# A change to a kernel

A Trainium2 kernel in Tile for eight cores. Each change is traced through the code before it is run; then its result is given, and at the end why.

## The inputs

From the reference program:

~~~python
D_MODEL = 1024
BATCH = 1
SEQ = 512
DEPTH = 1
MIX_WIDTH = 512
RG_BLOCKS = 8
RG_BLOCK = MIX_WIDTH // RG_BLOCKS
RG_C = 8.0
CONV_WIDTH = 4
SB_HEADS = 8
SB_HEAD_DIM = MIX_WIDTH // SB_HEADS
Q_BLOCK = 128
HG_HEADS = 4
HG_KEY_DIM = MIX_WIDTH // HG_HEADS
HG_VAL_DIM = MIX_WIDTH // HG_HEADS
HG_CHUNK = 64
D_FF = 4 * D_MODEL
N_BRANCH = 3
N_NORMS = 4
EPS = 1e-6
LB_FLOOR = 1e-30
IN_WIDTHS = (MIX_WIDTH,) * 8 + (D_MODEL,) * 3
D_IN = 8 * MIX_WIDTH + 3 * D_MODEL
kernel_name = "hybrid_rglru_stickbreak_hgrn2_trunk"
_drawn_inputs = setup_float32
def setup_float32(seed: int = 0) -> dict:
    key = jax.random.key(0)
    ks = jax.random.split(key, 20)
    f32 = jnp.float32
    nrm = lambda k, s: jax.random.normal(k, s, f32)
    x = nrm(ks[0], (BATCH, SEQ, D_MODEL))
    ln_gains = 1.0 + 0.02 * nrm(ks[1], (DEPTH, N_NORMS, D_MODEL))
    w_in = nrm(ks[2], (DEPTH, D_MODEL, D_IN)) * D_MODEL ** -0.5
    conv_w = nrm(ks[3], (DEPTH, CONV_WIDTH, MIX_WIDTH)) * CONV_WIDTH ** -0.5
    conv_b = 0.01 * nrm(ks[4], (DEPTH, MIX_WIDTH))
    rg_w_a = nrm(ks[5], (DEPTH, RG_BLOCKS, RG_BLOCK, RG_BLOCK)) * RG_BLOCK ** -0.5
    rg_b_a = 0.01 * nrm(ks[6], (DEPTH, MIX_WIDTH))
    rg_w_x = nrm(ks[7], (DEPTH, RG_BLOCKS, RG_BLOCK, RG_BLOCK)) * RG_BLOCK ** -0.5
    rg_b_x = 0.01 * nrm(ks[8], (DEPTH, MIX_WIDTH))
    u = jax.random.uniform(ks[9], (DEPTH, MIX_WIDTH), f32, minval=0.9, maxval=0.999)
    p = u ** (1.0 / RG_C)
    rg_lambda = jnp.log(p) - jnp.log1p(-p)
    lb_logits = 0.1 * nrm(ks[10], (DEPTH, MIX_WIDTH))
    hgrn_norm = 1.0 + 0.02 * nrm(ks[11], (DEPTH, HG_VAL_DIM))
    w_branch = nrm(ks[12], (DEPTH, N_BRANCH, MIX_WIDTH, D_MODEL)) * MIX_WIDTH ** -0.5
    w_out = nrm(ks[13], (DEPTH, D_MODEL, D_MODEL)) * D_MODEL ** -0.5
    w_up = nrm(ks[14], (DEPTH, D_MODEL, D_FF)) * D_MODEL ** -0.5
    w_down = nrm(ks[15], (DEPTH, D_FF, D_MODEL)) * D_FF ** -0.5
    return {"x": x, "ln_gains": ln_gains, "w_in": w_in, "conv_w": conv_w, "conv_b": conv_b,
            "rg_w_a": rg_w_a, "rg_b_a": rg_b_a, "rg_w_x": rg_w_x, "rg_b_x": rg_b_x,
            "rg_lambda": rg_lambda, "lb_logits": lb_logits, "hgrn_norm": hgrn_norm,
            "w_branch": w_branch, "w_out": w_out, "w_up": w_up, "w_down": w_down}
def setup_float32(seed=0):
    import zlib
    import numpy as np
    out = dict(_drawn_inputs(seed))
    spreads = {}
    factors = {}
    for name, (base, spread) in spreads.items():
        noise = np.random.default_rng([zlib.crc32(name.encode()), seed]).standard_normal(out[name].shape)
        drawn = base * np.exp(spread * noise) if base else spread * noise
        out[name] = __import__('jax').numpy.asarray(drawn.astype(out[name].dtype))
    for name, factor in factors.items():
        out[name] = (out[name] * factor).astype(out[name].dtype)
    return out
def setup_inputs():
    return {k: jnp.asarray(v).astype(jnp.bfloat16) for k, v in setup_float32(0).items()}
~~~

## The kernel

This version passes the check below. Lines that stand in the diff are not repeated here, as marked.

~~~python
import math
from concourse import mybir
import concourse.bass as bass
from concourse.masks import make_identity
bf = mybir.dt.bfloat16
f32 = mybir.dt.float32
AF = mybir.ActivationFunctionType
ALU = mybir.AluOpType
G8 = [list(range(8))]
ALLC = ("core_a", "core_b", "hbm")
def input_shard_spec():
    return {
        "w_up": (None, None, ALLC),
        "w_down": (None, ALLC, None),
        "conv_w": (None, None, ALLC),
        "conv_b": (None, ALLC),
        "rg_w_a": (None, ALLC, None, None),
        "rg_w_x": (None, ALLC, None, None),
        "rg_b_a": (None, ALLC),
        "rg_b_x": (None, ALLC),
        "rg_lambda": (None, ALLC),
        "hgrn_norm": (None, "hbm"),
    }
def kernel(tc, ins, outs):
    nc = tc.nc
    out = outs[0]
    ds = bass.ds
    V, S, P, T = nc.vector, nc.scalar, nc.gpsimd, nc.tensor
    x = ins["x"][0]
    w_in = ins["w_in"][0]
    with tc.sbuf_pool(name="sb", bufs=1) as sb, tc.psum_pool(name="ps", bufs=6) as pp, \
            tc.psum_pool(name="acc", bufs=1) as pa, \
            tc.manual_schedule(engines={mybir.EngineType.PE, mybir.EngineType.Activation, mybir.EngineType.Pool}):
        def ps(shape, dt=f32):
            return pp.tile(shape, dt, name="bank")
# ... lines 36 to 42 stand in the diff
        win = sb.tile([128, 8, 1024], bf, name="win", tag="big16")
        head = pid // 2
        def wload(eng, c0, n, off):
            eng.dma_start(out=win[:, :, c0:c0 + n],
                          in_=w_in[:, ds(off, n)].rearrange("(k p) n -> p k n", p=128))
        g0 = sb.tile([128, 8], bf, name="g0")
        cw = sb.tile([64, 4], bf, name="cw")
        cb = sb.tile([128, 1], bf, name="cb")
        bax = sb.tile([128, 1], bf, name="bax")
# ... lines 52 to 59 stand in the diff
        wload(nc.sync, 384, 64, pid * 64 + 512)
        wload(nc.sync, 448, 64, pid * 64 + 1024)
        wload(nc.sync, 512, 64, pid * 64)
        wload(nc.sync, 576, 64, pid * 64 + 3584)
        wload(nc.sync, 640, 384, pid * 384 + 4096)
        with nc.allow_non_contiguous_dma(reason="small per-channel vectors"):
            nc.sync.dma_start(out=cw[:], in_=ins["conv_w"][0].rearrange("k p -> p k"))
            for h in range(2):
                nc.sync.dma_start(out=cb[h * 64:(h + 1) * 64, :], in_=ins["conv_b"][0].rearrange("(p o) -> p o", o=1))
            nc.sync.dma_start(out=bax[0:64, :], in_=ins["rg_b_a"][0].rearrange("(p o) -> p o", o=1))
            nc.sync.dma_start(out=bax[64:128, :], in_=ins["rg_b_x"][0].rearrange("(p o) -> p o", o=1))
            nc.sync.dma_start(out=hgn[64:128, :], in_=ins["hgrn_norm"][0].rearrange("(p o) -> p o", o=1))
        nc.sync.dma_start(out=wax[:, 0:64], in_=ins["rg_w_a"][0, 0])
        nc.sync.dma_start(out=wax[:, 64:128], in_=ins["rg_w_x"][0, 0])
        wb = sb.tile([128, 3, 4, 1024], bf, name="wb", tag="big24")
        for br in range(3):
            nc.sync.dma_start(out=wb[:, br], in_=ins["w_branch"][0, br].rearrange("(j p) n -> p j n", p=128))
# ... lines 77 to 87 stand in the diff
        nc.sync.dma_start(out=wd[:], in_=ins["w_down"][0].rearrange("(k p) n -> p k n", p=128))
        zerom = sb.tile([128, 512], bf, name="zerom")
        V.memset(zerom[:], 0.0)
        nhalf = sb.tile([128, 1], f32, name="nhalf")
        P.memset(nhalf[:], -0.5)
        ident = sb.tile([128, 128], bf, name="ident")
        make_identity(nc, ident[:])
        negm = sb.tile([128, 128], bf, name="negm")
        P.affine_select(out=negm[:], in_=zerom[:, 0:128], pattern=[[-1, 128]], compare_op=ALU.is_gt, fill=-1e30,
                        base=0, channel_multiplier=1)
        onesm = sb.tile([128, 128], bf, name="onesm")
        V.memset(onesm[:], 1.0)
        masks = sb.tile([128, 6, 128], bf, name="masks")
        V.memset(masks[:, 1:6, :], 0.0)
        A3 = sb.tile([128, 4, 128], bf, name="A3")
        V.memset(A3[:], 0.0)
        epst = sb.tile([128, 1], f32, name="epst")
        V.memset(epst[:], 1e-6)
        warm = ps([128, 512])
        for _ in range(22):
            T.matmul(warm[:], zerom[:, 0:128], zerom[:], start=True, stop=True)
        dsg = sb.tile([128, 1], f32, name="dsg")
        S.activation(out=dsg[:], in_=zerom[:, 0:1], func=AF.Exp)
        g0f = sb.tile([128, 8], f32, name="g0f")
        V.tensor_copy(out=g0f[:], in_=g0[:])
        hT = sb.tile([128, 8, 512], bf, name="hT", tag="big8")
        fps = ps([128, 512])
        qps = ps([128, 512])
        vi = sb.tile([128, 4, 128], bf, name="vi")
        vps = ps([128, 4, 128])
        def stats(b):
            junk = sb.tile([128, 1024], bf, name="junk", bufs=2)
            ssq = sb.tile([128, 1], f32, name=f"ssq{b}")
            S.activation(out=junk[:], in_=xb[b][:], func=AF.Square, accum_out=ssq[:])
            ms = sb.tile([128, 1], f32, name=f"ms{b}")
            V.tensor_scalar(out=ms[:], in0=ssq[:], scalar1=1.0 / 1024, scalar2=1e-6, op0=ALU.mult, op1=ALU.add)
            inv = sb.tile([128, 1], f32, name=f"inv{b}")
            P.tensor_tensor(out=inv[:], in0=ms[:], in1=nhalf[:], op=ALU.pow)
            return inv
        invs = [stats(b) for b in range(4)]
        def norm_block(b):
            xs = sb.tile([128, 1024], bf, name="xs", bufs=2)
            V.tensor_scalar(out=xs[:], in0=xb[b][:], scalar1=invs[b][:], scalar2=None, op0=ALU.mult)
            tp = ps([128, 8, 128], bf)
            for k in range(8):
                T.transpose(tp[:, k, :], xs[:, k * 128:(k + 1) * 128], ident[:])
            if b == 1:
                for k in range(8):
                    S.activation(out=hT[:, k, b * 128:(b + 1) * 128], in_=tp[:, k, :], func=AF.Copy,
                                 scale=g0f[:, k:k + 1])
            else:
                V.tensor_tensor(out=hT[:, :, b * 128:(b + 1) * 128], in0=tp[:],
                                in1=g0f[:, :, None].to_broadcast([128, 8, 128]), op=ALU.mult)
        def fq(b, pst, c0):
            t = slice(b * 128, (b + 1) * 128)
            for k in range(8):
                T.matmul(pst[:, t], win[:, k, c0:c0 + 128], hT[:, k, t], start=(k == 0), stop=(k == 7))
        def vv(b):
            t = slice(b * 128, (b + 1) * 128)
            for k in range(8):
                T.matmul(vps[:, b, :], hT[:, k, t], win[:, k, 256:384], start=(k == 0), stop=(k == 7))
        def proj(c0):
            p_ = ps([128, 512])
            for k in range(8):
                T.matmul(p_[:], win[:, k, c0:c0 + 128], hT[:, k, :], start=(k == 0), stop=(k == 7))
            return p_
        norm_block(0)
        norm_block(1)
        fq(0, fps, 0)
        norm_block(2)
        fq(1, fps, 0)
        fq(0, qps, 128)
        norm_block(3)
        fq(1, qps, 128)
        fq(2, fps, 0)
        fq(2, qps, 128)
        vv(0)
        vv(1)
        fq(3, fps, 0)
        fq(3, qps, 128)
        vv(2)
        vv(3)
        lamf = sb.tile([64, 1], f32, name="lamf")
        V.tensor_copy(out=lamf[:], in_=lam[:])
        la = sb.tile([64, 1], f32, name="la")
        S.activation(out=la[:], in_=lamf[:], func=AF.Abs)
        S.activation(out=la[:], in_=la[:], func=AF.Exp, scale=-1.0)
        S.activation(out=la[:], in_=la[:], func=AF.Ln, bias=1.0)
        P.tensor_copy(out=masks[:, 0, :], in_=ident[:])
        for i in range(5):
            m = 1 << i
            v = masks[:, 1 + i, :].rearrange("p (n two m) -> p n two m", two=2, m=m)[:, :, 1, :]
            o = onesm[:].rearrange("p (n two m) -> p n two m", two=2, m=m)[:, :, 1, :]
            n = 128 // (2 * m)
            P.affine_select(out=v, in_=o, pattern=[[-2 * m, n], [0, m]], compare_op=ALU.is_ge, fill=0.0,
                            base=0, channel_multiplier=1)
            P.affine_select(out=v, in_=v, pattern=[[2 * m, n], [0, m]], compare_op=ALU.is_gt, fill=0.0,
                            base=m, channel_multiplier=-1)
        sf = sb.tile([128, 512], f32, name="sf")
        S.activation(out=sf[:], in_=fps[:], func=AF.Sigmoid)
        kk = sb.tile([128, 512], bf, name="kk")
        S.activation(out=kk[:], in_=fps[:], func=AF.Sigmoid, scale=-1.0)
        sq = sb.tile([128, 512], bf, name="sq")
        S.activation(out=sq[:], in_=qps[:], func=AF.Sigmoid)
        S.copy(out=vi[:], in_=vps[:])
        E = sb.tile([128, 512], f32, name="E1")
        V.tensor_scalar(out=E[:], in0=sf[:], scalar1=1e-30, scalar2=None, op0=ALU.add)
        qq = sb.tile([128, 512], bf, name="qq")
        V.tensor_tensor(out=qq[:], in0=qps[:], in1=sq[:], op=ALU.mult)
        Qr = sb.tile([128, 512], f32, name="Qr")
        V.tensor_tensor(out=Qr[:], in0=qq[:], in1=E[:], op=ALU.mult)
        Kr = sb.tile([128, 512], f32, name="Kr")
        P.tensor_copy(out=Kr[:], in_=kk[:])
        qkps = proj(384)
        rgps = proj(512)
        Lt = {}
        def level(m):
            nonlocal E
            L = sb.tile([128, 512], bf, name=f"L{m}")
            Lv = L[:].rearrange("p (n two m) -> p n two m", two=2, m=m)
            Qv = Qr[:].rearrange("p (n two m) -> p n two m", two=2, m=m)
            Kv = Kr[:].rearrange("p (n two m) -> p n two m", two=2, m=m)
            P.tensor_copy(out=Lv[:, :, 0, :], in_=Kv[:, :, 0, :])
            S.copy(out=Lv[:, :, 1, :], in_=Qv[:, :, 1, :])
            Lt[m] = L
            if m < 256:
                n = 512 // (2 * m)
                Ev = E[:].rearrange("p (n two) -> p n two", two=2)
                P.tensor_tensor(out=Kv[:, :, 0, :], in0=Kv[:, :, 0, :],
                                in1=Ev[:, :, 1:2].to_broadcast([128, n, m]), op=ALU.mult)
                V.tensor_tensor(out=Qv[:, :, 1, :], in0=Qv[:, :, 1, :],
                                in1=Ev[:, :, 0:1].to_broadcast([128, n, m]), op=ALU.mult)
# ... lines 220 to 242 stand in the diff
        for k in range(4):
            V.tensor_scalar(out=dg[:, k, :].rearrange("p (h f) -> p h f", h=2),
                            in0=ident[0:64, 0:64][:, None, :].to_broadcast([64, 2, 64]), scalar1=cwf[:, k:k + 1],
                            scalar2=None, op0=ALU.mult)
        cbf = sb.tile([128, 1], f32, name="cbf")
        V.tensor_copy(out=cbf[:], in_=cb[:])
        baxf = sb.tile([128, 1], f32, name="baxf")
        V.tensor_copy(out=baxf[:], in_=bax[:])
        lm = sb.tile([64, 1], f32, name="lm")
        V.tensor_scalar(out=lm[:], in0=lamf[:], scalar1=-1.0, scalar2=0.0, op0=ALU.mult, op1=ALU.max)
        chalf = sb.tile([64, 1], f32, name="chalf")
# ... lines 254 to 259 stand in the diff
            for tb, off in parts:
                n = 128 * (tb + 1)
                T.matmul(zp[:, off:off + n], qT[:, tb * 128:(tb + 1) * 128], kT[:, 0:n], start=True, stop=True,
# ... lines 263 to 314 stand in the diff
            T.matmul(ops[:, tblk * 128:(tblk + 1) * 128], vi[:, sblk, 64:128], A[:, col:col + 128],
                     start=False, stop=True, skip_group_check=True)
        def scores(lt, rt):
            sc = ps([128, 4, 128])
            for b in range(4):
                t = slice(b * 128, (b + 1) * 128)
                T.matmul(sc[:, b, :], lt[:, t], rt[:, t], start=True, stop=True)
            return sc
        def masked(i, sc):
            A = sb.tile([128, 512], bf, name="A", bufs=4)
            V.tensor_tensor(out=A[:].rearrange("p (b t) -> p b t", b=4), in0=sc[:],
                            in1=masks[:, i:i + 1, :].to_broadcast([128, 4, 128]), op=ALU.mult)
            return A
        def av4(A):
            for b in range(4):
# ... lines 330 to 343 stand in the diff
        order = [(3, s) for s in range(4)] + [(2, s) for s in range(3)] + [(0, 0)] + [(1, s) for s in range(2)]
        where = {p: i for i, p in enumerate(order)}
        for lo, hi in ((0, 8), (8, 10)):
            wtp = ps([128, hi - lo, 128], bf)
            for i in range(lo, hi):
# ... lines 349 to 514 stand in the diff
~~~

## The check

Each version is built for the chip and then run in the instruction-level simulator with its race detector on. The run must end, and the outputs must be finite and agree with the reference within bounds. A version can fail by a data race, a semaphore race, a deadlock, NaN or inf, wrong values, a read of memory that it has not written, or a refusal by the build. The simulator fills memory that was never written with NaN and refuses most reads of bytes that still belong to an earlier tile. Tile gives a tile its slot at its first write; tiles of one tag take their slots in the order in which the code first writes them, while other ready work may be reordered; a deadlock over slots is found when the kernel is built.

## Change 1, to the kernel above

~~~diff
--- before.py
+++ after.py
@@ -36,7 +36,7 @@
         xb = [sb.tile([128, 1024], bf, name=f"xin{b}") for b in range(4)]
         lam = sb.tile([64, 1], bf, name="lam")
         with nc.allow_non_contiguous_dma(reason="small per-channel vectors"):
-            nc.scalar.dma_start(out=lam[:], in_=ins["rg_lambda"][0].rearrange("(p o) -> p o", o=1))
+            nc.gpsimd.dma_start(out=lam[:], in_=ins["rg_lambda"][0].rearrange("(p o) -> p o", o=1))
         for b in range(4):
             nc.sync.dma_start(out=xb[b][:], in_=x[b * 128:(b + 1) * 128, :])
         pid = nc.partition_id()
@@ -52,8 +52,8 @@
         hgn = sb.tile([128, 1], bf, name="hgn")
         wax = sb.tile([64, 128], bf, name="wax")
         with nc.allow_non_contiguous_dma(reason="small per-channel vectors"):
-            nc.scalar.dma_start(out=g0[:], in_=ins["ln_gains"][0, 0].rearrange("(k p) -> p k", p=128))
-        wload(nc.scalar, 0, 128, head * 128 + 2560)
+            nc.gpsimd.dma_start(out=g0[:], in_=ins["ln_gains"][0, 0].rearrange("(k p) -> p k", p=128))
+        wload(nc.sync, 0, 128, head * 128 + 2560)
         wload(nc.sync, 128, 128, head * 128 + 2048)
         wload(nc.sync, 256, 64, pid * 64 + 1536)
         wload(nc.sync, 320, 64, pid * 64 + 3072)
@@ -77,11 +77,15 @@
         wo = sb.tile([128, 8, 1024], bf, name="wo")
         nc.sync.dma_start(out=wo[:], in_=ins["w_out"][0].rearrange("(k p) n -> p k n", p=128))
         xo = sb.tile([128, 512], bf, name="xo")
-        gb = sb.tile([128, 3, 512], bf, name="gb")
+        gb = sb.tile([128, 2, 512], bf, name="gb")
         for h in range(2):
             nc.sync.dma_start(out=xo[h * 64:(h + 1) * 64, :], in_=x[ds(pid * 64, 64), h * 512:(h + 1) * 512])
             nc.sync.dma_start(out=gb[h * 64:(h + 1) * 64],
-                              in_=ins["ln_gains"][0, 1:4, h * 512:(h + 1) * 512][None].to_broadcast([64, 3, 512]))
+                              in_=ins["ln_gains"][0, 1:3, h * 512:(h + 1) * 512][None].to_broadcast([64, 2, 512]))
+        g3 = sb.tile([128, 256], bf, name="g3")
+        for q in range(4):
+            nc.sync.dma_start(out=g3[q * 32:(q + 1) * 32],
+                              in_=ins["ln_gains"][0, 3:4, q * 256:(q + 1) * 256].to_broadcast([32, 256]))
         wu = sb.tile([128, 8, 512], bf, name="wu")
         nc.sync.dma_start(out=wu[:], in_=ins["w_up"][0].rearrange("(k p) n -> p k n", p=128))
         wd = sb.tile([128, 4, 1024], bf, name="wd")
@@ -220,23 +224,28 @@
                 E2 = sb.tile([128, n], f32, name=f"E{2 * m}")
                 V.tensor_tensor(out=E2[:], in0=Ev[:, :, 0], in1=Ev[:, :, 1], op=ALU.mult)
                 E = E2
-        y = sb.tile([64, 4, 512], bf, name="y")
+        yab = sb.tile([64, 2, 512], bf, name="yab")
+        yog = sb.tile([64, 2, 512], bf, name="yog")
         gt = sb.tile([128, 3, 512], bf, name="gt")
+        gr = sb.tile([128, 8, 3, 64], bf, name="gr")
+        yabr = sb.tile([64, 8, 2, 64], bf, name="yabr")
+        yogr = sb.tile([64, 8, 2, 64], bf, name="yogr")
+        coll = tc.collective(replica_groups=G8, shared_outs=[gr[:], yabr[:], yogr[:]], sems=3, stream="a")
+        cc = coll.__enter__()
+        def a2a(i, dst, src):
+            inc = cc.remote_dma_broadcast_einops(dst[:], src[:].rearrange("p c (s f) -> p c s f", s=8),
+                                                 remote_sem=cc.sems[i], rearrange="R p c S f -> S p R c f")
+            cc.wait_inc(cc.sems[i], inc, acquire=[dst[:]])
         qT = sb.tile([64, 512], bf, name="qT")
         kT = sb.tile([64, 512], bf, name="kT")
         S.activation(out=qT[:], in_=qkps[0:64, :], func=AF.Copy, scale=0.125)
+        level(1)
         S.copy(out=kT[:], in_=qkps[64:128, :])
-        level(1)
-        gp0 = proj(640)
-        xr = sb.tile([64, 515], bf, name="xr")
-        V.memset(xr[:, 0:3], 0.0)
-        S.copy(out=xr[:, 3:515], in_=rgps[0:64, :])
-        sg = sb.tile([128, 512], bf, name="sg")
-        S.activation(out=sg[64:128, :], in_=rgps[64:128, :], func=AF.Sigmoid)
-        hgnf = sb.tile([128, 1], f32, name="hgnf")
-        V.tensor_copy(out=hgnf[64:128, :], in_=hgn[64:128, :])
-        V.scalar_tensor_tensor(out=y[:, 3, :], in0=rgps[64:128, :], scalar=hgnf[64:128, :], in1=sg[64:128, :],
-                               op0=ALU.mult, op1=ALU.mult)
+        onesf = sb.tile([64, 1], f32, name="onesf")
+        V.memset(onesf[:], 1.0)
+        gsc = sb.tile([128, 1], f32, name="gsc")
+        V.memset(gsc[0:64, :], 1.0)
+        V.tensor_copy(out=gsc[64:128, :], in_=hgn[64:128, :])
         cwf = sb.tile([64, 4], f32, name="cwf")
         V.tensor_copy(out=cwf[:], in_=cw[:])
         dg = sb.tile([64, 4, 128], bf, name="dg")
@@ -254,6 +263,9 @@
         V.tensor_scalar(out=chalf[:], in0=lm[:], scalar1=la[:], scalar2=-4.0, op0=ALU.add, op1=ALU.mult)
         chunks = [(512, [(3, 0)]), (512, [(2, 0), (0, 384)]), (256, [(1, 0)])]
         wts = {}
+        prs = {tb: sb.tile([128, 128 * (tb + 1) + 1], bf, name=f"pr{tb}") for tb in range(4)}
+        for tb in range(4):
+            V.memset(prs[tb][:, 128 * (tb + 1):], 1.0)
         def attn_z(ci):
             w, parts = chunks[ci]
             zp = ps([128, w])
@@ -263,52 +275,64 @@
                          skip_group_check=True)
                 T.matmul(zp[:, off + n - 128:off + n], ident[:], negm[:], start=False, stop=True,
                          skip_group_check=True)
+            return zp
+        def attn_w(ci, zp):
+            w, parts = chunks[ci]
             keep = sb.tile([128, w], f32, name=f"keep{ci}", tag=f"keep{ci}")
             S.activation(out=keep[:], in_=zp[:], func=AF.Sigmoid, scale=-1.0)
             sz = sb.tile([128, w], bf, name=f"sz{ci}")
             S.activation(out=sz[:], in_=zp[:], func=AF.Sigmoid)
             for tb, off in parts:
                 n = 128 * (tb + 1)
-                pr = sb.tile([128, n + 1], bf, name=f"pr{tb}")
-                P.memset(pr[:, n:n + 1], 1.0)
                 kv = keep[:, off:off + n][:, ::-1]
-                V.tensor_tensor_scan(out=pr[:, 0:n][:, ::-1], data0=kv, data1=kv, initial=1.0,
+                V.tensor_tensor_scan(out=prs[tb][:, 0:n][:, ::-1], data0=kv, data1=kv, initial=1.0,
                                      op0=ALU.mult, op1=ALU.min)
                 wt = sb.tile([128, n], bf, name=f"wt{tb}")
-                V.tensor_tensor(out=wt[:], in0=sz[:, off:off + n], in1=pr[:, 1:n + 1], op=ALU.mult)
+                V.tensor_tensor(out=wt[:], in0=sz[:, off:off + n], in1=prs[tb][:, 1:n + 1], op=ALU.mult)
                 wts[tb] = wt
-        attn_z(0)
-        S.activation(out=gt[:, 0, :], in_=gp0[:], func=AF.Sigmoid)
+        z0 = attn_z(0)
+        z1 = attn_z(1)
+        z2 = attn_z(2)
         level(2)
+        xr = sb.tile([128, 515], bf, name="xr")
+        V.memset(xr[:, 0:3], 0.0)
+        S.activation(out=xr[:, 3:515], in_=rgps[:], func=AF.Copy, scale=gsc[:])
+        attn_w(0, z0)
+        level(4)
+        sg = sb.tile([128, 512], bf, name="sg")
+        S.activation(out=sg[64:128, :], in_=rgps[64:128, :], func=AF.Sigmoid)
+        attn_w(1, z1)
+        level(8)
+        attn_w(2, z2)
         cps = ps([128, 512])
         for k in range(4):
-            T.matmul(cps[:], dg[:, k, :], xr[:, k:k + 512], start=(k == 0), stop=(k == 3))
+            T.matmul(cps[:], dg[:, k, :], xr[0:64, k:k + 512], start=(k == 0), stop=(k == 3))
+        level(16)
         xc = sb.tile([128, 512], bf, name="xc")
         S.activation(out=xc[:], in_=cps[:], func=AF.Identity, bias=cbf[:])
-        attn_z(1)
-        gp1 = proj(768)
+        gp0 = proj(640)
         rps = ps([128, 512])
         T.matmul(rps[:], wax[:], xc[0:64, :], start=True, stop=True)
-        level(4)
+        level(32)
         ri = sb.tile([128, 512], f32, name="ri", tag="sf")
         S.activation(out=ri[:], in_=rps[:], func=AF.Sigmoid, bias=baxf[:])
         th = sb.tile([64, 512], f32, name="th")
         S.activation(out=th[:], in_=ri[0:64, :], func=AF.Tanh, scale=chalf[:])
-        attn_z(2)
         nth = sb.tile([64, 512], f32, name="nth")
         V.tensor_scalar(out=nth[:], in0=th[:], scalar1=-1.0, scalar2=0.0, op0=ALU.mult, op1=ALU.max)
-        rec = sb.tile([64, 512], f32, name="rec", tag="E1")
-        V.tensor_scalar(out=rec[:], in0=nth[:], scalar1=1.0, scalar2=None, op0=ALU.add)
-        V.reciprocal(out=rec[:], in_=rec[:])
+        den = sb.tile([64, 512], f32, name="den", tag="E1")
+        V.tensor_scalar(out=den[:], in0=nth[:], scalar1=1.0, scalar2=None, op0=ALU.add)
+        level(64)
+        S.activation(out=gt[:, 0, :], in_=gp0[:], func=AF.Sigmoid)
+        level(128)
+        level(256)
+        rec = sb.tile([64, 512], f32, name="rec")
+        P.tensor_tensor(out=rec[:], in0=onesf[:].to_broadcast([64, 512]), in1=den[:], op=ALU.divide)
         a = sb.tile([64, 512], f32, name="a")
         V.scalar_tensor_tensor(out=a[:], in0=th[:], scalar=1.0, in1=rec[:], op0=ALU.add, op1=ALU.mult)
         ix = sb.tile([64, 512], f32, name="ix")
         P.tensor_tensor(out=ix[:], in0=ri[64:128, :], in1=xc[64:128, :], op=ALU.mult)
-        ixr = sb.tile([64, 512], f32, name="ixr")
-        P.tensor_tensor(out=ixr[:], in0=ix[:], in1=rec[:], op=ALU.mult)
-        level(8)
-        S.activation(out=gt[:, 1, :], in_=gp1[:], func=AF.Sigmoid)
-        level(16)
+        P.tensor_tensor(out=yog[:, 1, :], in0=xr[64:128, 3:515], in1=sg[64:128, :], op=ALU.mult)
         ops = pa.tile([64, 512], f32, name="ops")
         T.matmul(ops[:], zerom[:, 0:64], zerom[:], start=True, stop=True, skip_group_check=True)
         def av(A, col, sblk, tblk):
@@ -330,14 +354,9 @@
                 av(A, b * 128, b, b)
         A0 = masked(0, scores(kk, qq))
         A1 = masked(1, scores(Lt[1], Lt[1]))
-        gp2 = proj(896)
-        S.activation(out=gt[:, 2, :], in_=gp2[:], func=AF.Sigmoid)
-        av4(A0)
-        av4(A1)
-        A0 = masked(2, scores(Lt[2], Lt[2]))
-        A1 = masked(3, scores(Lt[4], Lt[4]))
-        level(32)
-        level(64)
+        gp1 = proj(768)
+        S.activation(out=gt[:, 1, :], in_=gp1[:], func=AF.Sigmoid)
+        A2 = masked(2, scores(Lt[2], Lt[2]))
         av4(A0)
         av4(A1)
         wT = sb.tile([128, 10, 128], bf, name="wT")
@@ -349,166 +368,216 @@
                 tb, s_ = order[i]
                 T.transpose(wtp[:, i - lo, :], wts[tb][:, s_ * 128:(s_ + 1) * 128], ident[:])
             S.copy(out=wT[:, lo:hi, :], in_=wtp[:])
+        gp2 = proj(896)
+        S.activation(out=gt[:, 2, :], in_=gp2[:], func=AF.Sigmoid)
         sqn = sb.tile([64, 512], f32, name="sqn", tag="keep0")
         S.activation(out=sqn[:], in_=nth[:], func=AF.Sqrt)
         mu = sb.tile([64, 512], f32, name="mu", tag="keep1")
-        V.scalar_tensor_tensor(out=mu[:], in0=sqn[:], scalar=2.0, in1=ixr[:], op0=ALU.mult, op1=ALU.mult)
+        V.scalar_tensor_tensor(out=mu[:], in0=sqn[:], scalar=2.0, in1=rec[:], op0=ALU.mult, op1=ALU.mult)
+        V.tensor_tensor(out=mu[:], in0=mu[:], in1=ix[:], op=ALU.mult)
         V.tensor_copy(out=mu[:, 0:1], in_=ix[:, 0:1])
-        V.tensor_tensor_scan(out=y[:, 0, :], data0=a[:], data1=mu[:], initial=0.0, op0=ALU.mult, op1=ALU.add)
-        A0 = masked(4, scores(Lt[8], Lt[8]))
-        A1 = masked(5, scores(Lt[16], Lt[16]))
-        level(128)
-        level(256)
+        V.tensor_tensor_scan(out=yab[:, 0, :], data0=a[:], data1=mu[:], initial=0.0, op0=ALU.mult, op1=ALU.add)
         ybp = pa.tile([64, 512], f32, name="ybp")
         for tb in range(4):
             for s_ in range(tb + 1):
                 T.matmul(ybp[:, tb * 128:(tb + 1) * 128], vi[:, s_, 0:64], wT[:, where[(tb, s_)], :],
                          start=(s_ == 0), stop=(s_ == tb))
-        S.copy(out=y[:, 1, :], in_=ybp[:])
-        av4(A0)
-        av4(A1)
+        S.copy(out=yab[:, 1, :], in_=ybp[:])
+        a2a(0, gr, gt)
+        a2a(1, yabr, yab)
+        A3m = masked(3, scores(Lt[4], Lt[4]))
+        av4(A2)
+        A4 = masked(4, scores(Lt[8], Lt[8]))
+        av4(A3m)
+        A5 = masked(5, scores(Lt[16], Lt[16]))
+        av4(A4)
         sc = scores(Lt[32], Lt[32])
         S.copy(out=A3[0:32, :, 32:64], in_=sc[0:32, :, 32:64])
         S.copy(out=A3[64:96, :, 96:128], in_=sc[64:96, :, 96:128])
         sc = scores(Lt[64], Lt[64])
         S.copy(out=A3[0:64, :, 64:128], in_=sc[0:64, :, 64:128])
+        av4(A5)
         sc = ps([128, 2, 128])
         for j in range(2):
             T.matmul(sc[:, j, :], Lt[128][:, 2 * j * 128:(2 * j + 1) * 128],
                      Lt[128][:, (2 * j + 1) * 128:(2 * j + 2) * 128], start=True, stop=True)
-        A0 = sb.tile([128, 512], bf, name="A", bufs=4)
-        S.copy(out=A0[:, 0:256], in_=sc[:].rearrange("p b t -> p (b t)"))
+        A6 = sb.tile([128, 512], bf, name="A", bufs=4)
+        S.copy(out=A6[:, 0:256], in_=sc[:].rearrange("p b t -> p (b t)"))
         sc = ps([128, 2, 256])
         for j in range(2):
             T.matmul(sc[:, j, :], Lt[256][:, j * 128:(j + 1) * 128], Lt[256][:, 256:512], start=True, stop=True)
-        A1 = sb.tile([128, 512], bf, name="A", bufs=4)
-        V.tensor_copy(out=A1[:], in_=sc[:].rearrange("p b t -> p (b t)"))
+        A7 = sb.tile([128, 512], bf, name="A", bufs=4)
+        S.copy(out=A7[:], in_=sc[:].rearrange("p b t -> p (b t)"))
         av4(A3[:].rearrange("p b t -> p (b t)"))
-        av(A0, 0, 0, 1)
-        av(A0, 128, 2, 3)
+        av(A6, 0, 0, 1)
+        av(A6, 128, 2, 3)
         for j in range(2):
             for tb in range(2):
-                av(A1, j * 256 + tb * 128, j, 2 + tb)
-        V.tensor_copy(out=y[:, 2, :], in_=ops[:])
-        gr = sb.tile([128, 8, 3, 64], bf, name="gr")
-        with tc.collective(replica_groups=G8, shared_outs=[gr[:]], sems=1, stream="a") as cc:
-            (rcv,) = cc.sems
-            inc = cc.remote_dma_broadcast_einops(gr[:], gt[:].rearrange("p c (s f) -> p c s f", s=8), remote_sem=rcv,
-                                                 rearrange="R p c S f -> S p R c f")
-            cc.wait_inc(rcv, inc, acquire=[gr[:]])
-        yr = sb.tile([64, 8, 4, 64], bf, name="yr")
-        with tc.collective(replica_groups=G8, shared_outs=[yr[:]], sems=1, stream="a") as cc:
-            (rcv,) = cc.sems
-            inc = cc.remote_dma_broadcast_einops(yr[:], y[:].rearrange("p c (s f) -> p c s f", s=8), remote_sem=rcv,
-                                                 rearrange="R p c S f -> S p R c f")
-            cc.wait_inc(rcv, inc, acquire=[yr[:]])
-        yK = sb.tile([128, 4, 4, 64], bf, name="yK")
-        yrv = yr[:].rearrange("p (j two) c f -> p j two c f", two=2)
-        V.tensor_copy(out=yK[0:64], in_=yrv[:, :, 0])
-        V.tensor_copy(out=yK[64:128], in_=yrv[:, :, 1])
-        osq = sb.tile([128, 4, 64], bf, name="osq")
-        V.tensor_tensor(out=osq[:], in0=yK[:, :, 2, :], in1=yK[:, :, 2, :], op=ALU.mult)
-        nps = ps([128, 256])
-        T.matmul(nps[:], onesm[:], osq[:].rearrange("p j f -> p (j f)"), start=True, stop=True)
-        rin = sb.tile([128, 256], f32, name="rin")
-        S.activation(out=rin[:], in_=nps[:], func=AF.Sqrt, scale=1.0 / 128, bias=epst[:])
-        V.reciprocal(out=rin[:], in_=rin[:])
-        og = sb.tile([128, 4, 64], f32, name="og")
-        V.tensor_tensor(out=og[:], in0=yK[:, :, 2, :], in1=yK[:, :, 3, :], op=ALU.mult)
-        yc = sb.tile([128, 4, 64], bf, name="yc")
-        V.tensor_tensor(out=yc[:], in0=og[:], in1=rin[:].rearrange("p (j f) -> p j f", j=4), op=ALU.mult)
+                av(A7, j * 256 + tb * 128, j, 2 + tb)
+        S.copy(out=yog[:, 0, 0:256], in_=ops[:, 0:256])
+        V.tensor_copy(out=yog[:, 0, 256:512], in_=ops[:, 256:512])
+        a2a(2, yogr, yog)
+        coll.__exit__(None, None, None)
         pair = sb.tile([128, 128], f32, name="pair")
         P.memset(pair[:], 0.0)
         for o in (0, 64, -64):
             P.affine_select(out=pair[:], in_=pair[:], pattern=[[-1, 128]], compare_op=ALU.not_equal, fill=1.0,
                             base=o, channel_multiplier=1)
+        quad = sb.tile([128, 128], f32, name="quad")
+        P.memset(quad[:], 0.0)
+        for o in (0, 32, -32, 64, -64, 96, -96):
+            P.affine_select(out=quad[:], in_=quad[:], pattern=[[-1, 128]], compare_op=ALU.not_equal, fill=1.0,
+                            base=o, channel_multiplier=1)
+        st = sb.tile([128, 4], f32, name="st")
+        def jk(w=512):
+            t_ = sb.tile([128, 512], bf, name="jk", tag="junk", bufs=2)
+            return t_[:, 0:w]
+        S.activation(out=jk(), in_=xo[:], func=AF.Square, accum_out=st[:, 3:4])
+        yK = sb.tile([128, 2, 4, 64], bf, name="yK")
+        yK2 = sb.tile([128, 2, 4, 64], bf, name="yK2")
+        for r_, k_ in ((yabr, yK), (yogr, yK2)):
+            rv = r_[:].rearrange("p (j two) c f -> p two c j f", two=2)
+            V.tensor_copy(out=k_[0:64], in_=rv[:, 0])
+            V.tensor_copy(out=k_[64:128], in_=rv[:, 1])
         grv = gr[:].rearrange("p r c f -> p (r c) f")
         mg = sb.tile([128, 8, 64], f32, name="mg", tag="Qr")
         mT = sb.tile([128, 8, 64], bf, name="mT")
         tt = sb.tile([128, 8, 64], f32, name="tt", tag="Kr")
-        for br in range(3):
+        def branch(br, rhs):
             bp = ps([128, 8, 64])
             for c in range(8):
                 for j in range(4):
-                    rhs = yc[:, j, :] if br == 2 else yK[:, j, br, :]
-                    T.matmul(bp[:, c, :], wb[:, br, j, c * 128:(c + 1) * 128], rhs, start=(j == 0), stop=(j == 3))
-            gsl = grv[:, br * 8:(br + 1) * 8, :]
-            if br == 0:
-                V.tensor_tensor(out=mg[:], in0=bp[:], in1=gsl, op=ALU.mult)
-            else:
-                V.tensor_tensor(out=tt[:], in0=bp[:], in1=gsl, op=ALU.mult)
-                V.tensor_tensor(out=(mg if br == 1 else mT)[:], in0=mg[:], in1=tt[:], op=ALU.add)
+                    T.matmul(bp[:, c, :], wb[:, br, j, c * 128:(c + 1) * 128], rhs[:, j, :],
+                             start=(j == 0), stop=(j == 3))
+            return bp
+        bpa = branch(0, yK[:, 0])
+        V.tensor_tensor(out=mg[:], in0=bpa[:], in1=grv[:, 0:8, :], op=ALU.mult)
+        bpb = branch(1, yK[:, 1])
+        osq = sb.tile([128, 4, 64], bf, name="osq")
+        V.tensor_tensor(out=osq[:], in0=yK2[:, 0], in1=yK2[:, 0], op=ALU.mult)
+        nps = ps([128, 256])
+        T.matmul(nps[:], onesm[:], osq[:].rearrange("p j f -> p (j f)"), start=True, stop=True)
+        rin = sb.tile([128, 256], f32, name="rin")
+        S.activation(out=rin[:], in_=nps[:], func=AF.Sqrt, scale=1.0 / 128, bias=epst[:])
+        og = sb.tile([128, 4, 64], f32, name="og")
+        V.tensor_tensor(out=og[:], in0=yK2[:, 0], in1=yK2[:, 1], op=ALU.mult)
+        yc = sb.tile([128, 4, 64], bf, name="yc")
+        P.tensor_tensor(out=yc[:], in0=og[:], in1=rin[:].rearrange("p (j f) -> p j f", j=4), op=ALU.divide)
+        V.tensor_tensor(out=tt[:], in0=bpb[:], in1=grv[:, 8:16, :], op=ALU.mult)
+        P.tensor_tensor(out=mg[:], in0=mg[:], in1=tt[:], op=ALU.add)
+        bpc = branch(2, yc)
+        tt2 = sb.tile([128, 8, 64], f32, name="tt2", tag="sf")
+        for i in range(2):
+            cs = slice(i * 4, i * 4 + 4)
+            V.tensor_tensor(out=tt2[:, cs], in0=bpc[:, cs], in1=grv[:, 16 + i * 4:20 + i * 4, :], op=ALU.mult)
+            V.tensor_tensor(out=mT[:, cs], in0=mg[:, cs], in1=tt2[:, cs], op=ALU.add)
         op_ = ps([128, 512])
         for c in range(8):
             for h in range(2):
                 T.matmul(op_[h * 64:(h + 1) * 64, :], mT[:, c, :], wo[:, c, h * 512:(h + 1) * 512],
                          start=(c == 0), stop=(c == 7))
-        def rnorm(src, tag):
-            jk = sb.tile([128, 512], bf, name="jk")
-            s1 = sb.tile([128, 1], f32, name=f"s1{tag}")
-            S.activation(out=jk[:], in_=src, func=AF.Square, accum_out=s1[:])
-            p1 = ps([128, 1])
-            T.matmul(p1[:], pair[:], s1[:], start=True, stop=True)
-            r = sb.tile([128, 1], f32, name=f"r{tag}")
-            S.activation(out=r[:], in_=p1[:], func=AF.Sqrt, scale=1.0 / 1024, bias=epst[:])
-            V.reciprocal(out=r[:], in_=r[:])
-            return r
-        r1 = rnorm(op_[:], "a")
+        og1 = sb.tile([128, 512], f32, name="og1", tag="th")
+        V.tensor_tensor(out=og1[:], in0=op_[:], in1=gb[:, 0, :], op=ALU.mult)
+        S.activation(out=jk(), in_=op_[:], func=AF.Square, accum_out=st[:, 0:1])
+        S.activation(out=jk(), in_=og1[:], func=AF.Square, accum_out=st[:, 1:2])
+        V.scalar_tensor_tensor(out=jk(), in0=og1[:], scalar=2.0, in1=xo[:], op0=ALU.mult, op1=ALU.mult,
+                               accum_out=st[:, 2:3])
+        stp = ps([128, 4])
+        T.matmul(stp[:], pair[:], st[:], start=True, stop=True)
+        r1 = sb.tile([128, 1], f32, name="r1")
+        S.activation(out=r1[:], in_=stp[:, 0:1], func=AF.Sqrt, scale=1.0 / 1024, bias=epst[:])
+        V.reciprocal(out=r1[:], in_=r1[:])
+        n2 = sb.tile([128, 1], f32, name="n2")
+        stc = sb.tile([128, 4], f32, name="stc")
+        V.tensor_copy(out=stc[:], in_=stp[:])
+        V.scalar_tensor_tensor(out=n2[:], in0=stc[:, 1:2], scalar=r1[:], in1=stc[:, 2:3], op0=ALU.mult, op1=ALU.add)
+        V.scalar_tensor_tensor(out=n2[:], in0=n2[:], scalar=r1[:], in1=stc[:, 3:4], op0=ALU.mult, op1=ALU.add)
+        r2 = sb.tile([128, 1], f32, name="r2")
+        V.tensor_scalar(out=n2[:], in0=n2[:], scalar1=0.0, scalar2=None, op0=ALU.max)
+        S.activation(out=r2[:], in_=n2[:], func=AF.Sqrt, scale=1.0 / 1024, bias=epst[:])
         x1 = sb.tile([128, 512], f32, name="x1")
-        V.scalar_tensor_tensor(out=x1[:], in0=op_[:], scalar=r1[:], in1=gb[:, 0, :], op0=ALU.mult, op1=ALU.mult)
-        V.tensor_tensor(out=x1[:], in0=x1[:], in1=xo[:], op=ALU.add)
-        r2 = rnorm(x1[:], "b")
+        V.scalar_tensor_tensor(out=x1[:], in0=og1[:], scalar=r1[:], in1=xo[:], op0=ALU.mult, op1=ALU.add)
+        V.reciprocal(out=r2[:], in_=r2[:])
         h2 = sb.tile([128, 512], bf, name="h2")
-        V.scalar_tensor_tensor(out=h2[:], in0=x1[:], scalar=r2[:], in1=gb[:, 1, :], op0=ALU.mult, op1=ALU.mult)
-        tp = ps([128, 4, 2, 64], bf)
+        h2T = [sb.tile([128, 2, 2, 64], bf, name=f"h2T{i}") for i in range(2)]
+        ha = [sb.tile([128, 8, 4, 64], bf, name=f"ha{i}") for i in range(2)]
+        with tc.collective(replica_groups=G8, shared_outs=[t_[:] for t_ in ha], sems=2, stream="b") as cc:
+            for i in range(2):
+                cs = slice(i * 256, (i + 1) * 256)
+                V.scalar_tensor_tensor(out=h2[:, cs], in0=x1[:, cs], scalar=r2[:], in1=gb[:, 1, cs], op0=ALU.mult,
+                                       op1=ALU.mult)
+                tp = ps([128, 2, 2, 64], bf)
+                for c in range(2):
+                    T.transpose(tp[:, c].rearrange("p h f -> p (h f)"),
+                                h2[:, (2 * i + c) * 128:(2 * i + c + 1) * 128], ident[:])
+                S.copy(out=h2T[i][:].rearrange("p h c f -> p c h f"), in_=tp[:])
+                inc = cc.remote_dma_broadcast_einops(ha[i][:], h2T[i][:].rearrange("p h c f -> p (h c) f"),
+                                                     remote_sem=cc.sems[i], repeat="R p k f -> S p R k f")
+                cc.wait_inc(cc.sems[i], inc, acquire=[ha[i][:]])
+        u = sb.tile([128, 4, 512], bf, name="u")
+        ups = [ps([128, 512]) for _ in range(4)]
+        for i in range(2):
+            for c in range(4):
+                for j in range(4):
+                    k = (j // 2) * 4 + 2 * i + j % 2
+                    T.matmul(ups[c][:].rearrange("p (r f) -> p r f", r=8), wu[:, k, c * 128:(c + 1) * 128],
+                             ha[i][:, :, j, :], start=(i == 0 and j == 0), stop=(i == 1 and j == 3))
         for c in range(4):
-            T.transpose(tp[:, c].rearrange("p h f -> p (h f)"), h2[:, c * 128:(c + 1) * 128], ident[:])
-        h2T = sb.tile([128, 2, 4, 64], bf, name="h2T")
-        V.tensor_copy(out=h2T[:].rearrange("p h c f -> p c h f"), in_=tp[:])
-        ha = sb.tile([128, 8, 8, 64], bf, name="ha")
-        with tc.collective(replica_groups=G8, shared_outs=[ha[:]], sems=1, stream="a") as cc:
-            (rcv,) = cc.sems
-            inc = cc.remote_dma_broadcast_einops(ha[:], h2T[:].rearrange("p h c f -> p (h c) f"), remote_sem=rcv,
-                                                 repeat="R p k f -> S p R k f")
-            cc.wait_inc(rcv, inc, acquire=[ha[:]])
-        u = sb.tile([128, 4, 512], bf, name="u")
-        for c in range(4):
-            up = ps([128, 512])
-            for k in range(8):
-                T.matmul(up[:].rearrange("p (r f) -> p r f", r=8), wu[:, k, c * 128:(c + 1) * 128], ha[:, :, k, :],
-                         start=(k == 0), stop=(k == 7))
             rl = sb.tile([128, 512], bf, name="rl", bufs=2)
-            S.activation(out=rl[:], in_=up[:], func=AF.Relu)
+            S.activation(out=rl[:], in_=ups[c][:], func=AF.Relu)
             V.tensor_tensor(out=u[:, c, :], in0=rl[:], in1=rl[:], op=ALU.mult)
-        dd = sb.tile([128, 8, 512], bf, name="dd", tag="big8")
-        for s in range(8):
-            dp = ps([128, 512])
-            for c in range(4):
-                for h in range(2):
-                    T.matmul(dp[h * 64:(h + 1) * 64, :], u[:, c, s * 64:(s + 1) * 64], wd[:, c, h * 512:(h + 1) * 512],
-                             start=(c == 0), stop=(c == 3))
-            if s % 2:
-                V.tensor_copy(out=dd[:, s, :], in_=dp[:])
-            else:
-                S.copy(out=dd[:, s, :], in_=dp[:])
-        dr = sb.tile([128, 8, 512], bf, name="dr", tag="big16")
-        with tc.collective(replica_groups=G8, shared_outs=[dr[:]], sems=1, stream="a") as cc:
-            (rcv,) = cc.sems
-            inc = cc.remote_dma_broadcast_einops(dr[:], dd[:], remote_sem=rcv, rearrange="R p S f -> S p R f")
-            cc.wait_inc(rcv, inc, acquire=[dr[:]])
-        mp = ps([128, 512])
-        for r in range(8):
-            T.matmul(mp[:], ident[:], dr[:, r, :], start=(r == 0), stop=(r == 7))
-        r3 = rnorm(mp[:], "c")
-        yo = sb.tile([128, 512], bf, name="yo")
-        yt = sb.tile([128, 512], f32, name="yt", tag="sf")
-        V.scalar_tensor_tensor(out=yt[:], in0=mp[:], scalar=r3[:], in1=gb[:, 2, :], op0=ALU.mult, op1=ALU.mult)
-        V.tensor_tensor(out=yo[:], in0=yt[:], in1=x1[:], op=ALU.add)
-        yall = sb.tile([128, 8, 512], bf, name="yall", tag="big24")
-        with tc.collective(replica_groups=G8, shared_outs=[yall[:]], sems=1, stream="a") as cc:
-            (rcv,) = cc.sems
-            inc = cc.remote_dma_broadcast_einops(yall[:], yo[:], remote_sem=rcv, repeat="R p f -> S p R f")
-            cc.wait_inc(rcv, inc, acquire=[yall[:]])
-        for h in range(2):
-            (nc.sync if h == 0 else nc.scalar).dma_start(
-                out=out[0].rearrange("(r f) (h c) -> h f r c", r=8, h=2)[h], in_=yall[h * 64:(h + 1) * 64])
+        x1q = [sb.tile([128, 256], f32, name=f"x1q{i}") for i in range(2)]
+        for hf in range(2):
+            for q in range(4):
+                P.tensor_copy(out=x1q[hf][q * 32:(q + 1) * 32, :],
+                              in_=x1[(q // 2) * 64 + hf * 32:(q // 2) * 64 + hf * 32 + 32,
+                                     (q % 2) * 256:(q % 2) * 256 + 256])
+        dd_ = sb.tile([128, 2, 8, 256], bf, name="dd", tag="big8")
+        dd = [dd_[:, i] for i in range(2)]
+        dr_ = sb.tile([128, 2, 8, 256], bf, name="dr", tag="big16")
+        dr = [dr_[:, i] for i in range(2)]
+        yo = [sb.tile([128, 256], bf, name=f"yo{i}") for i in range(2)]
+        yall_ = sb.tile([128, 2, 8, 256], bf, name="yall", tag="big24")
+        yall = [yall_[:, i] for i in range(2)]
+        with tc.collective(replica_groups=G8, shared_outs=[dr_[:], yall_[:]], sems=4, stream="c") as cc:
+            for hf in range(2):
+                for s2 in range(4):
+                    dp = ps([128, 2, 256])
+                    for si in range(2):
+                        s_ = s2 * 2 + si
+                        for c in range(4):
+                            for q in range(4):
+                                T.matmul(dp[q * 32:(q + 1) * 32, si, :],
+                                         u[:, c, s_ * 64 + hf * 32:s_ * 64 + hf * 32 + 32],
+                                         wd[:, c, q * 256:(q + 1) * 256], start=(c == 0), stop=(c == 3),
+                                         tile_position=(0, q * 32))
+                    if s2 % 2:
+                        V.tensor_copy(out=dd[hf][:, 2 * s2:2 * s2 + 2, :], in_=dp[:])
+                    else:
+                        S.copy(out=dd[hf][:, 2 * s2:2 * s2 + 2, :], in_=dp[:])
+                inc = cc.remote_dma_broadcast_einops(dr[hf], dd[hf], remote_sem=cc.sems[hf],
+                                                     rearrange="R p S f -> S p R f")
+                cc.wait_inc(cc.sems[hf], inc, acquire=[dr[hf]])
+            for hf in range(2):
+                mp = ps([128, 256])
+                for r in range(8):
+                    T.matmul(mp[:], ident[:], dr[hf][:, r, :], start=(r == 0), stop=(r == 7))
+                s3 = sb.tile([128, 1], f32, name=f"s3{hf}")
+                S.activation(out=jk(256), in_=mp[:], func=AF.Square, accum_out=s3[:])
+                yt = sb.tile([128, 256], f32, name=f"yt{hf}")
+                V.tensor_tensor(out=yt[:], in0=mp[:], in1=g3[:], op=ALU.mult)
+                p3 = ps([128, 1])
+                T.matmul(p3[:], quad[:], s3[:], start=True, stop=True)
+                r3 = sb.tile([128, 1], f32, name=f"r3{hf}")
+                S.activation(out=r3[:], in_=p3[:], func=AF.Sqrt, scale=1.0 / 1024, bias=epst[:])
+                V.reciprocal(out=r3[:], in_=r3[:])
+                V.scalar_tensor_tensor(out=yo[hf][:], in0=yt[:], scalar=r3[:], in1=x1q[hf][:], op0=ALU.mult,
+                                       op1=ALU.add)
+                inc = cc.remote_dma_broadcast_einops(yall[hf], yo[hf][:], remote_sem=cc.sems[2 + hf],
+                                                     repeat="R p f -> S p R f")
+                cc.wait_inc(cc.sems[2 + hf], inc, acquire=[yall[hf]])
+        for hf in range(2):
+            for q in range(4):
+                nc.sync.dma_start(
+                    out=out[0].rearrange("(r h f) (q c) -> h q f r c", r=8, h=2, q=4)[hf, q],
+                    in_=yall[hf][q * 32:(q + 1) * 32])
~~~

### Trace

1. The hunks in order.
 - `lam` and `g0` loads move from the scalar queue to gpsimd. The first `win` block moves to sync.
 - `gb` shrinks to two gains and `g3` [128,256] is added.
 - `y` is split into `yab` and `yog`. One long collective "a" holds `gr`, `yabr`, `yogr` with three semaphores.
 - `xr` becomes 128 partitions, scaled by `gsc`.
 - `prs` are hoisted, `attn_z` is split from `attn_w`, and the levels move earlier. `den` takes tag E1 and `rec` is its own tile.
 - The score tiles `A0` to `A2`, `A3m` and `A4` to `A7` are re-ordered over tag `A`, four slots.
 - The tail is rebuilt: `pair`, `quad`, `st`, `jk` on tag junk, `yK2`, `og1` on tag th, and `tt2` on tag sf.
 - `ha` is split in two (stream "b"). `dd_`, `dr_`, `yall_` are split in halves (stream "c", four semaphores). The output DMAs are rewritten.

2. Loads. Both gpsimd loads are plain bf16 copies with no transpose, which the Trainium skill allows on that queue. `g3[q*32:(q+1)*32]` takes 256 columns of gain 3 for q = 0..3, so all 128 partitions are written. `gb[:, 2]` is no longer read anywhere. Closed.

3. PSUM banks. Do three score banks at once exhaust the six `bank` slots? At `z2 = attn_z(2)` the live tiles are `rgps`, `z0`, `z1`, `z2`, with `qkps` freed by the `qT` and `kT` copies. Before `cps`, ScalarE has in its own order issued the reads of `rgps` and of the three z tiles. Then `cps`, `gp0`, `rps` are open: three. `gp0` waits until after `level(64)`, and nothing it waits for needs a further bank. In the tail, `ups` takes four banks and the two `tp` tiles are freed by the `h2T` copies, which come before the broadcasts. `ops` and `ybp` are the other two banks. No cycle.

4. Reused tags. E1: its last readers are in `level(1)`, while `den` comes after `level(32)`. sf: `ri` is read by `th` and `ix`, long before `tt2`. th: read by `nth` and `a` before `og1`. Qr and Kr: `level(256)` precedes `mg` and `tt`. keep0/keep1: read by the scans before `sqn` and `mu`. Tag A: at `A3m` the live set is `A2` and `A3m`. `A4` follows `av4(A2)`, and `A7` coexists only with `A6` once `av4(A5)` is done. At most three are live. Closed.

5. Level chain. Calls run 1, 2, 4, 8, 16, 32, 64, 128, 256 in order, so `E` halves correctly each time. Every `Lt[m]` exists before its `scores`. The product sums onto `ops` still cover masks 0 to 5, 32, 64, 128 and 256. `A3` (the zeroed tile) and `A3m` are different names, so the final `av4(A3[:]...)` still uses the right tile.

6. RG arithmetic. `xr[0:64]` is scaled by 1.0 and `xr[64:128]` by `hgn`. `gsc` is written on both halves, and `hgn[64:128]` is loaded. `yog[:, 1]` = rg·hgn·sigmoid(rg), the old `y[:, 3]`. Its two Pool inputs both start at partition 64. `mu` = 2·sqn·rec·ix equals the old product, and column 0 is still replaced by `ix`. `prs[tb][:, n:]` is set to 1.0 and columns 0..n-1 by the scan, before `[:, 1:n + 1]` is read.

7. Two engines on one bank. `S.copy(... ops[:, 0:256])` and `V.tensor_copy(... ops[:, 256:512])` read the same bank, as do `op_` and `mp` readers. The Trainium skill's PSUM page counts read against read as a collision, so is an order needed? All these accesses are to one tile, and Tile serializes same-bank pairs of two engines within a tensor. Closed.

8. Exchange "a". Each `a2a(i)` uses its own `cc.sems[i]`, so no wait can be met by another transfer's increment. Every core issues 0, 1, 2 in the same order. `gt`, `yab`, `yog` are complete before their sends and are not rewritten. Even if a wait holds Pool, nothing Pool owes to `yog` comes after `a2a(1)`: `yog[:, 1]` was issued earlier. The receive views `p (j two) c f -> p two c j f` put rank 2j on partitions 0–63 and rank 2j+1 on 64–127, as before.

9. Norm algebra. `st` columns are op², og1², 2·og1·xo and xo², all four written before the `pair` matmul. `n2` = (s1·r1 + s2)·r1 + s3, which is the sum of (og1·r1 + xo)². `stc` moves the PSUM values into SBUF, so no instruction takes two PSUM tensors. The `accum_out` of `scalar_tensor_tensor` must sum; the Trainium skill does not say which op it folds with. A residual risk.

10. FFN. For i, j: h = j//2, c = j%2, and the feature block is h·4 + 2i + c. The code has `k = (j // 2) * 4 + 2 * i + j % 2`. First trip k=0; i=0, j=2 gives 4; last i=1, j=3 gives 7. `start` is set only at i=0, j=0 in each of four separate banks. Correct.

11. `dp`. [128,2,256] f32 is exactly 2048 B. For si=0 the four quadrant groups run c=0..3. At si=1, c=0 clears bits over the bank in that quadrant, after the si=0 sums have finished, and data stays. Interleaved groups are in different 32-partition quadrants, which the Trainium skill calls independent. `tile_position=(0, q * 32)` matches the output starts 0, 32, 64, 96; all use one row tile. Closed.

12. Final half-exchange. `dd[hf]` partition q·32+f holds token s·64+hf·32+f and columns q·256 onward. `x1q` copies rows (q//2)·64+hf·32 and columns (q%2)·256: q=3, hf=1 gives rows 96–127 and columns 256–511, i.e. features 768–1023. `quad` joins partitions equal mod 32 through offsets 0, ±32, ±64, ±96. The output view `(r h f) (q c)` agrees. Four semaphores serve four transfers. `dr_` reuses `win` (last read `gp2`) and `yall_` reuses `wb` (last read `branch(2, yc)`), both finished before stream "c" data can be produced. The peer handshake is inside the collective, which is not printed.

13. SBUF space, bytes per partition with 32-byte padding.
 - Loads and weights (xin 8192, big16 16384, big24 24576, wo 16384, wu and wd 16384, xo/gb/g3 3584, small 448): 85952.
 - Constants 4480, big8 8192, vi 1024, junk 4096 and stats 384, xs 4096, lamf/la 64: 108288.
 - sf to Kr 11264, L 9216, E2..E256 2080: 130848.
 - Exchange buffers 14336, qT/kT 2048, dg and small 1248: 148480.
 - prs 2688, keep 5120, sz 2560, wt 2560: 161408.
 - xr/sg/xc 3104, th/nth/rec/a/ix 10240, A 4096, wT 2560: 181408.
 - pair/quad/st 1056, yK and yK2 2048, mT 1024, osq/rin/og/yc 3072, small 128: 188736.
 - x1/h2/h2T 4096, ha 8192, u 4096, rl 2048: 207168.
 - x1q 2048, yo 1024, small 128, yt 2048: 212416.
 The usable space is about 212,800, so about 400 bytes remain. It fits, narrowly, unless the builder holds unseen constants larger than that.

14. New operands. Pool `divide` has SBUF operands only (`den`, `rin`), with `onesf` broadcast along the free dimension. ScalarE `Copy` with a per-partition `scale` is legal. VectorE instructions with two SBUF inputs all start in the same quadrant. Closed.

15. Weighing. No certain fault was found. The riskiest access is the remote write into `yall_` over `wb`; it closes because `yo` depends on `mT`, after `branch(2, yc)`, with the collective's own ready handshake assumed. The thin margin of about 400 bytes is the largest remaining doubt (H), then the fold of `accum_out` (F). The forecast is a pass.

Verdict before the run: it passes the check (chance of passing: 80 in 100).

### Result

The version was refused by the build.

~~~text
AssertionError: tensor_tensor on nc.gpsimd: divide with in0 dt.float32, in1 dt.float32 and out dt.float32 has no Pool-engine datapath: with a floating-point out the Pool engine runs only pow, or add, subtract and mult on floating-point inputs (neuron-cc: NCC_IBIR766 "the Pool engine only supports pow/add/subtract/mult for float TensorTensor", or NCC_IXCG966 / NCC_IXCG083 when in0 is a 32- or 64-bit integer); use nc.vector.tensor_tensor
~~~

## Trying a fix

The build refuses a `tensor_tensor` on `nc.gpsimd` with op `divide`: in0, in1 and out are all float32, and with a floating-point out Pool runs only pow, or add, subtract and mult. Change 1 wrote that form for `rec`: `onesf`, `den` and `rec` are all f32, which matches the three dtypes of the message. The same slip stands further down in `yc`: `og` and `rin` are f32 and `yc` is bf16, so its out is floating point as well. The build stops at its first refusal and would reach that line next. Step 14 let both through because their operands lie in SBUF, which is not the rule at issue. A repair has to supply both quotients on an engine that has the operation. The message names `nc.vector.tensor_tensor`, so both lines move to `V` with their operands unchanged. The other Pool `tensor_tensor` lines printed use pow, mult or add.

~~~diff
--- before.py
+++ after.py
@@ -328,5 +328,5 @@
         level(256)
         rec = sb.tile([64, 512], f32, name="rec")
-        P.tensor_tensor(out=rec[:], in0=onesf[:].to_broadcast([64, 512]), in1=den[:], op=ALU.divide)
+        V.tensor_tensor(out=rec[:], in0=onesf[:].to_broadcast([64, 512]), in1=den[:], op=ALU.divide)
         a = sb.tile([64, 512], f32, name="a")
         V.scalar_tensor_tensor(out=a[:], in0=th[:], scalar=1.0, in1=rec[:], op0=ALU.add, op1=ALU.mult)
@@ -463,5 +463,5 @@
         V.tensor_tensor(out=og[:], in0=yK2[:, 0], in1=yK2[:, 1], op=ALU.mult)
         yc = sb.tile([128, 4, 64], bf, name="yc")
-        P.tensor_tensor(out=yc[:], in0=og[:], in1=rin[:].rearrange("p (j f) -> p j f", j=4), op=ALU.divide)
+        V.tensor_tensor(out=yc[:], in0=og[:], in1=rin[:].rearrange("p (j f) -> p j f", j=4), op=ALU.divide)
         V.tensor_tensor(out=tt[:], in0=bpb[:], in1=grv[:, 8:16, :], op=ALU.mult)
         P.tensor_tensor(out=mg[:], in0=mg[:], in1=tt[:], op=ALU.add)
~~~

Both divisions reach the engine that the message names, and each pair of SBUF inputs starts at partition 0. No tile, tag or bank is added, and Pool's order only loses two instructions, so neither a new slot cycle nor a larger space total arises; the quotients are the same. What remains is what the refusal hid: the thin margin of step 13, the fold of `accum_out` on VectorE, and the three restructured collectives. These keep the forecast moderate. Chance of passing: 66 in 100.

The patched version stopped with an error in the simulator.

~~~text
concourse.bass_interp.WorkerFailure: Worker process crashed during simulation: 1 (exit code 1), 2 (exit code 1), 3 (exit code 1), 4 (exit code 1), 5 (exit code 1), 6 (exit code 1), 7 (exit code 1), 8 (exit code 1)
Worker 1 raised NotImplementedError: DVE TensorTensor wait:S[DVE_88]>=65 out=[dt.float32@rec_617_set:[[512, 64], [1, 512]]] in=[dt.float32@onesf_470_set:[[1, 64], [0, 512]], dt.float32@den_597_set:[[512, 64], [1, 512]]] op=AluOpType.divide  update:S[DVE_88]++1 layer=timed_kernel: divide has no VectorE implementation on trn2 (neuron-cc rejects it); use GpSimd
(The other workers' errors are in this exception's `raised`, and on stderr.)
~~~

### A second try, on top of the first

The first fault is gone, since the build no longer refuses, but the first patch fell short: it moved `divide` to an engine that lacks it on trn2. The new message names a DVE TensorTensor with out `rec`, in `onesf` (step 0 over 512) and `den`, op divide, and says that VectorE has no implementation of it. That is the patched `rec` line; `yc` carries the same op. The message's own advice, GpSimd, is closed for these lines by the first refusal, because their outs are floating point. A repair has to form both quotients without `divide`. The kernel before the change used `V.reciprocal` for both. So `rec` becomes the reciprocal of `den`, `rin` is inverted in place, and `yc` becomes a multiply, which Pool has for floats. `onesf` then has no reader and goes.

~~~diff
--- before.py
+++ after.py
@@ -242,6 +242,4 @@
         level(1)
         S.copy(out=kT[:], in_=qkps[64:128, :])
-        onesf = sb.tile([64, 1], f32, name="onesf")
-        V.memset(onesf[:], 1.0)
         gsc = sb.tile([128, 1], f32, name="gsc")
         V.memset(gsc[0:64, :], 1.0)
@@ -328,5 +326,5 @@
         level(256)
         rec = sb.tile([64, 512], f32, name="rec")
-        V.tensor_tensor(out=rec[:], in0=onesf[:].to_broadcast([64, 512]), in1=den[:], op=ALU.divide)
+        V.reciprocal(out=rec[:], in_=den[:])
         a = sb.tile([64, 512], f32, name="a")
         V.scalar_tensor_tensor(out=a[:], in0=th[:], scalar=1.0, in1=rec[:], op0=ALU.add, op1=ALU.mult)
@@ -463,5 +461,6 @@
         V.tensor_tensor(out=og[:], in0=yK2[:, 0], in1=yK2[:, 1], op=ALU.mult)
         yc = sb.tile([128, 4, 64], bf, name="yc")
-        V.tensor_tensor(out=yc[:], in0=og[:], in1=rin[:].rearrange("p (j f) -> p j f", j=4), op=ALU.divide)
+        V.reciprocal(out=rin[:], in_=rin[:])
+        P.tensor_tensor(out=yc[:], in0=og[:], in1=rin[:].rearrange("p (j f) -> p j f", j=4), op=ALU.mult)
         V.tensor_tensor(out=tt[:], in0=bpb[:], in1=grv[:, 8:16, :], op=ALU.mult)
         P.tensor_tensor(out=mg[:], in0=mg[:], in1=tt[:], op=ALU.add)
~~~

No `divide` is left in the printed code, and `V.reciprocal` on f32 tiles already ran in the passing kernel for `rec` and `rin`. Pool returns to its place between `og` and the sum into `mg`, with a float multiply. Space falls by one small tile, and the last build already got through allocation. The simulation stopped at `rec`, so the exchanges, the `accum_out` fold and the half-row tail are still untested; they are the remaining risk. Chance of passing: 75 in 100.

The patched version passed the check.

The run confirms that both quotients are computed without `divide`, and it clears the doubts left open in the forecasts for the simulator only, since the patched version was not run on a chip. The patch cures the fault. It gives up `rec` on Pool and adds a VectorE `V.reciprocal` for `rin`; the multiply for `yc` stays on Pool. The first try's "an engine that has the operation" does not hold: for these float operands neither Pool nor VectorE has it.

## Why change 1 failed

The deciding rule comes from the build's message: with a floating-point output, the Pool engine's tensor_tensor runs only pow, or add, subtract and mult on floating-point inputs. The run of the first try adds a second rule: `divide` in a tensor_tensor has no VectorE implementation on trn2. Before the change both places were safe because `V.reciprocal` formed the inverses of `rec` and `rin`, and the products were multiplies.

On a chip. The build refuses this version, so no program exists and nothing reaches a chip.

The trace in hindsight. Step 14 went wrong: "Pool `divide` has SBUF operands only (`den`, `rin`), with `onesf` broadcast along the free dimension." It tested memory and broadcast and assumed that Pool can divide floats. The printed code gave grounds for doubt: its other Pool tensor_tensor calls use pow, mult or add, such as `op=ALU.pow` for `inv`, and reciprocals ran as `V.reciprocal`. That pattern is a hint, not proof; knowing the operation list of each engine settles it.

Step 15 then named the thin margin of about 400 bytes as the largest remaining doubt. The first try left every tile in place and its build went through, so space was not the fault. The `accum_out` lines that step 9 doubted stand unchanged in the patched version, which agrees with the reference in the simulator. Step 8 left open whether a wait holds Pool; by default `cc.wait_inc` holds no engine.

To carry over. When a change moves arithmetic to a Pool tensor_tensor with a floating-point output, check the operation itself, not only operands and memory: it must be pow, or add, subtract or mult on floating-point inputs. A float quotient cannot simply move to a VectorE tensor_tensor either, since that has no divide on trn2; form it with `V.reciprocal` and a multiply.
